# Output projection `w_out`: seven-product scheme on the first 512 tokens, with weight operands split and stored to DRAM during the input projection

A Trainium2 kernel in Tile, reviewed for correctness before it was run.

## The reference

~~~python
import math
import jax, jax.numpy as jnp
from jax import lax
import numpy as np
D_MODEL = 1024
BATCH = 1
SEQ = 1024
DEPTH = 1
CHUNK = 64
HEAD_DIM = 64
N_HEADS_A = 8
N_HEADS_B = 8
WIDTH_A = N_HEADS_A * HEAD_DIM
WIDTH_B = N_HEADS_B * HEAD_DIM
LEFT_CHUNKS = 8
BAND = (LEFT_CHUNKS + 1) * CHUNK
REL_CLIP = 256
N_REL = 2 * REL_CLIP + 1
SB_BLOCK = 128
D_FF = -(-8 * D_MODEL // (3 * 256)) * 256
IN_COLS = 3 * WIDTH_A + 3 * WIDTH_B + 2 * D_MODEL
DEEPNORM_ALPHA = (2 * DEPTH) ** 0.25
DEEPNORM_BETA = (8 * DEPTH) ** -0.25
LN_EPS = 1e-5
kernel_name = "hybrid_chunk_relbias_stickbreaking_deepnorm"
def layer_norm(x, g, b):
    xf = x.astype(jnp.float32)
    mu = jnp.mean(xf, axis=-1, keepdims=True)
    var = jnp.mean(jnp.square(xf - mu), axis=-1, keepdims=True)
    y = (xf - mu) * lax.rsqrt(var + LN_EPS) * g.astype(jnp.float32) + b.astype(jnp.float32)
    return y.astype(x.dtype)
def chunk_band_attention(q, k, v, rel_bias):
    B, S, H, dh = q.shape
    nc = S // CHUNK
    qc = q.reshape(B, nc, CHUNK, H, dh)
    pad = ((0, 0), (LEFT_CHUNKS * CHUNK, 0), (0, 0), (0, 0))
    kp = jnp.pad(k, pad).reshape(B, nc + LEFT_CHUNKS, CHUNK, H, dh)
    vp = jnp.pad(v, pad).reshape(B, nc + LEFT_CHUNKS, CHUNK, H, dh)
    kb = jnp.concatenate([kp[:, j:j + nc] for j in range(LEFT_CHUNKS + 1)], axis=2)
    vb = jnp.concatenate([vp[:, j:j + nc] for j in range(LEFT_CHUNKS + 1)], axis=2)
    scores = jnp.einsum('bcqhd,bckhd->bhcqk', qc, kb).astype(jnp.float32) / math.sqrt(dh)
    i = jnp.arange(CHUNK)[:, None]
    p = jnp.arange(BAND)[None, :]
    dist = LEFT_CHUNKS * CHUNK + i - p
    idx = jnp.clip(dist, -REL_CLIP, REL_CLIP) + REL_CLIP
    bias = rel_bias.astype(jnp.float32)[:, idx]
    valid = (jnp.arange(nc)[:, None] + jnp.arange(BAND)[None, :] // CHUNK - LEFT_CHUNKS) >= 0
    scores = scores + bias[None, :, None, :, :]
    scores = jnp.where(valid[None, None, :, None, :], scores, -jnp.inf)
    probs = jax.nn.softmax(scores, axis=-1).astype(v.dtype)
    out = jnp.einsum('bhcqk,bckhd->bcqhd', probs, vb)
    return out.reshape(B, S, H * dh)
def stick_breaking_attention(q, k, v):
    B, S, H, dh = q.shape
    nb = S // SB_BLOCK
    scale = 1.0 / math.sqrt(dh)
    qb = q.reshape(B, nb, SB_BLOCK, H, dh).transpose(1, 0, 2, 3, 4)
    key_pos = jnp.arange(S)
    def one_block(args):
        q_blk, blk = args
        z = jnp.einsum('bqhd,bshd->bhqs', q_blk, k).astype(jnp.float32) * scale
        t = blk * SB_BLOCK + jnp.arange(SB_BLOCK)
        causal = (key_pos[None, :] < t[:, None])[None, None]
        log_keep = jnp.where(causal, jax.nn.log_sigmoid(-z), 0.0)
        suffix = lax.cumsum(log_keep, axis=3, reverse=True) - log_keep
        log_w = jnp.where(causal, jax.nn.log_sigmoid(z) + suffix, -jnp.inf)
        w = jnp.exp(log_w).astype(v.dtype)
        return jnp.einsum('bhqs,bshd->bqhd', w, v)
    out = lax.map(one_block, (qb, jnp.arange(nb)))
    return out.transpose(1, 0, 2, 3, 4).reshape(B, S, H * dh)
def setup_inputs(seed: int = 0) -> dict:
    key = jax.random.key(seed)
    ks = jax.random.split(key, 16)
    D = D_MODEL
    x = jax.random.normal(ks[0], (BATCH, SEQ, D), jnp.float32)
    w_in = jax.random.normal(ks[1], (DEPTH, D, IN_COLS), jnp.float32) * D ** -0.5
    col_scale = jnp.concatenate([
        jnp.ones((2 * WIDTH_A,)), jnp.full((WIDTH_A,), DEEPNORM_BETA),
        jnp.ones((2 * WIDTH_B,)), jnp.full((WIDTH_B,), DEEPNORM_BETA),
        jnp.ones((2 * D,))]).astype(jnp.float32)
    w_in = w_in * col_scale
    b_gate = 0.01 * jax.random.normal(ks[2], (DEPTH, 2 * D), jnp.float32)
    rel_bias = 0.1 * jax.random.normal(ks[3], (DEPTH, N_HEADS_A, N_REL), jnp.float32)
    w_proj_a = jax.random.normal(ks[4], (DEPTH, WIDTH_A, D), jnp.float32) * WIDTH_A ** -0.5
    w_proj_b = jax.random.normal(ks[5], (DEPTH, WIDTH_B, D), jnp.float32) * WIDTH_B ** -0.5
    w_out = jax.random.normal(ks[6], (DEPTH, D, D), jnp.float32) * (D ** -0.5 * DEEPNORM_BETA)
    ln1_g = 1.0 + 0.02 * jax.random.normal(ks[7], (DEPTH, D), jnp.float32)
    ln1_b = 0.02 * jax.random.normal(ks[8], (DEPTH, D), jnp.float32)
    w_ffn_in = jax.random.normal(ks[9], (DEPTH, D, 2 * D_FF), jnp.float32) * D ** -0.5
    w_ffn_out = jax.random.normal(ks[10], (DEPTH, D_FF, D), jnp.float32) * (D_FF ** -0.5 * DEEPNORM_BETA)
    ln2_g = 1.0 + 0.02 * jax.random.normal(ks[11], (DEPTH, D), jnp.float32)
    ln2_b = 0.02 * jax.random.normal(ks[12], (DEPTH, D), jnp.float32)
    return {"x": x, "w_in": w_in, "b_gate": b_gate, "rel_bias": rel_bias,
            "w_proj_a": w_proj_a, "w_proj_b": w_proj_b, "w_out": w_out,
            "ln1_g": ln1_g, "ln1_b": ln1_b, "w_ffn_in": w_ffn_in,
            "w_ffn_out": w_ffn_out, "ln2_g": ln2_g, "ln2_b": ln2_b}
def reference(x, w_in, b_gate, rel_bias, w_proj_a, w_proj_b, w_out,
              ln1_g, ln1_b, w_ffn_in, w_ffn_out, ln2_g, ln2_b):
    B, S, D = x.shape
    split_pts = np.cumsum([WIDTH_A, WIDTH_A, WIDTH_A, WIDTH_B, WIDTH_B, WIDTH_B, D]).tolist()
    for l in range(DEPTH):
        h = x @ w_in[l]
        qa, ka, va, qb, kb, vb, ga, gb = jnp.split(h, split_pts, axis=-1)
        heads_a = lambda t: t.reshape(B, S, N_HEADS_A, HEAD_DIM)
        heads_b = lambda t: t.reshape(B, S, N_HEADS_B, HEAD_DIM)
        y_a = chunk_band_attention(heads_a(qa), heads_a(ka), heads_a(va), rel_bias[l]) @ w_proj_a[l]
        y_b = stick_breaking_attention(heads_b(qb), heads_b(kb), heads_b(vb)) @ w_proj_b[l]
        gate_a = jax.nn.sigmoid(ga + b_gate[l, :D])
        gate_b = jax.nn.sigmoid(gb + b_gate[l, D:])
        mix = (gate_a * y_a + gate_b * y_b) @ w_out[l]
        x = layer_norm(DEEPNORM_ALPHA * x + mix, ln1_g[l], ln1_b[l])
        gu = x @ w_ffn_in[l]
        g, u = jnp.split(gu, 2, axis=-1)
        ffn = (jax.nn.silu(g) * u) @ w_ffn_out[l]
        x = layer_norm(DEEPNORM_ALPHA * x + ffn, ln2_g[l], ln2_b[l])
    return x
_drawn_inputs = setup_inputs
def setup_inputs(seed=0):
    import zlib
    import numpy as np
    out = dict(_drawn_inputs(seed))
    spreads = {}
    factors = {'b_gate': 64.0,
     'rel_bias': 8.0,
     'w_proj_a': 3.309,
     'ln1_g': 2.749,
     'ln1_b': 2.86,
     'ln2_g': 7.991,
     'ln2_b': 8.159}
    for name, (base, spread) in spreads.items():
        noise = np.random.default_rng([zlib.crc32(name.encode()), seed]).standard_normal(out[name].shape)
        drawn = base * np.exp(spread * noise) if base else spread * noise
        out[name] = __import__('jax').numpy.asarray(drawn.astype(out[name].dtype))
    for name, factor in factors.items():
        out[name] = (out[name] * factor).astype(out[name].dtype)
    return out
~~~

## The kernel before

This version passed the check below.

Parts that the change does not touch are left out, as marked.

~~~python
from contextlib import ExitStack
import numpy as np
import concourse.bacc as _bacc
import concourse.bass as bass
import concourse.tile as tile
from concourse import bass_utils, mybir
from concourse.masks import make_identity
from concourse._compat import with_exitstack
F32 = mybir.dt.float32
F32R = mybir.dt.float32r
AF = mybir.ActivationFunctionType
ALU = mybir.AluOpType
PSUM = bass.MemoryType.PSUM
DRAM = bass.MemoryType.DRAM
P = 128
S = 1024
D = 1024
KT = D // P
DH = 64
N_PAIR = 4
N_REL = 513
D_FF = 2816
NF = D_FF // P
ALPHA = 2.0 ** 0.25
EPS = 1e-5
BIG = 1e30
HW = 512
LO, HI = slice(0, HW), slice(HW, 2 * HW)
LAG = 2
LEAD = ((6, 8, 9, 9, 10, 10, 11, 11, 12, 12, 13, 13), (7, 8, 9, 9, 10, 10, 11, 11, 12, 12, 13, 14))
FILL = (18, 18, 18, 18, 18, 18, 18, 34, 40, 40, 39, 39, 40, 38, 38, 38)
AHEAD = 8
SLOTS = dict(bw=9, pt=4, yt=3, qs=2, kh=2, kl=2, v=2, gt=3, kp=4, op=8, xt=16)
BANKS = dict(mm=2, sc=2, tr=3, pv=1)
@with_exitstack
def hybrid_trunk_kernel(ctx: ExitStack, tc, x, xt, w_first, w_v, w_in, b_gate, rel_bias, w_proj,
                        w_out, ln1_g, ln1_b, w_ffn_in, w_ffn_out, ln2_g, ln2_b, out):
    nc = tc.nc
    cst = ctx.enter_context(tc.tile_pool(name="cst", bufs=1))
    sml = ctx.enter_context(tc.tile_pool(name="sml", bufs=4))
    ps = ctx.enter_context(tc.tile_pool(name="ps", bufs=1, space=PSUM))
    dr = ctx.enter_context(tc.tile_pool(name="dr", bufs=1, space=DRAM))
    pool = ctx.enter_context(tc.tile_pool(name="slots", bufs=1))
    def slot(tag, name, dtype=F32):
        return pool.tile([P, 1024], dtype, tag=tag, name=name, bufs=SLOTS[tag])
    turn_of = {}
    def cycle(tags, name, dtype=F32):
        turn_of[tags] = turn_of.get(tags, -1) + 1
        return slot(tags[turn_of[tags] % len(tags)], name, dtype)
    QKV = ("qs", "kh", "kl", "v")
    def bank(tag, name):
        return ps.tile([P, HW], F32, tag=tag, name=name, bufs=BANKS[tag])
    def dram(name, n):
        return [dr.tile([P, 1024], F32, name=f"{name}{i}") for i in range(n)]
# ... lines 55 to 57 left out
    ident = cst.tile([P, P], F32, name="ident")
    make_identity(nc, ident)
    neghalf = cst.tile([P, 1], F32, name="neghalf")
    nc.gpsimd.memset(neghalf, -0.5)
    bg = cst.tile([P, 16], F32, name="bg")
    q_dr = [dr.tile([2 * P, S], F32, name=f"q_dr{i}") for i in range(8)]
    k_dr = [dr.tile([2 * P, S], F32, name=f"k_dr{i}") for i in range(8)]
    v_dr = [dr.tile([P, 8192], F32, name=f"v_dr{i}") for i in range(2)]
# ... lines 66 to 70 left out
    SEVEN = [(f0, f0 + 2) for f0 in (2, 6, 10, 14)]
    ORDER = (1, 2, 6, 5, 7, 3, 4)
    s_dr = [[dram(f"s_dr{g}_{hf}_", 7) for hf in range(2)] for g in range(4)]
    rel_dr = dr.tile([8, 896], F32, name="rel_dr")
    def split(dst_h, dst_l, src):
        return (nc.scalar.copy(dst_h, src),
                nc.vector.tensor_tensor(dst_l, src, dst_h.bitcast(F32), ALU.subtract))
    def mm3(acc, pairs):
        n = len(pairs)
        i = 0
# ... lines 81 to 85 left out
    def prep_left(W, nm, src, tag="op", raw="gt"):
        L = W["L"] = slot(raw, f"wL{nm}")
        dma(L, src)
        W["hl"] = split_w(L, f"wl{nm}", tag)
    def split_w(raw, nm, tag):
        h = slot(tag, f"{nm}h", F32R)
        l = slot(tag, f"{nm}l", F32R)
        split(h, l, raw)
        return h, l
    def prep_right(W, nm, src, tag, tag_a=None):
        W["R"] = slot("gt", f"wR{nm}")
        dma(W["R"], src)
        right_sums_b(W, nm, tag)
        right_sums_a(W, nm, tag_a or tag)
    def right_sums_b(W, nm, tag):
        sub = ALU.subtract
        L, R = W["L"], W["R"]
# ... lines 103 to 113 left out
    def prep_last(W, nm, tag):
        c = slot(tag, f"wc{nm}", F32R)
        split(c[:, LO], c[:, HI], W["R"][:, HI])
        W["c"] = c
    def product(acc, W, ops, p, first):
        if p == 3:
            wh, wl = W["c"][:, LO], W["c"][:, HI]
# ... lines 121 to 130 left out
    added = []
    def pair_steps(nm, W, ops, c, done, xtag="mm"):
        st = {}
        def begin(key, tag, p):
            st[key] = bank(tag, f"{key}{nm}")
            product(st[key], W, ops, p, True)
        def add(dst, src):
            added[:] = [nc.vector.tensor_tensor(dst, src, dst, ALU.add)]
        def p1():
# ... lines 140 to 167 left out
    V_AT = 5
    work.insert(V_AT, ("v",))
    N_GATE, N_SQUASHED = 5, 4
# ... lines 171 to 188 left out
    warm = cst.tile([P, 256], F32, name="warm")
# ... lines 190 to 249 left out
    def project_plain(i):
        pair = work[i][1]
        accs = {(side, half.start): bank("pv" if side and half == HI else "tr",
                                         f"plain{side}_{half.start}")
                for half in (LO, HI) for side in range(2)}
        def part(side, half, k, first, last):
            o = (k // 2 % 2) * HW + side * 2 * P + (k % 2) * P
            wh, wl = (t[:, o:o + P] for t in w0hl[k // 4])
# ... lines 258 to 263 left out
        for side in range(2):
            for k in order_k:
                part(side, HI, k, k == 0, k == KT - 1)
        def take():
            for side, (scale, d) in enumerate(((-0.125, q_dr), (1.0, k_dr))):
                h = cycle(("qs", "kl"), f"hi{side}_{i}", F32R)
# ... lines 270 to 278 left out
    def project(i):
# ... lines 280 to 307 left out
        return pair_steps(f"p{i}", Wa[i], ops_x, c, done, "pv" if i == 3 else "mm")
    v_src = [[None] * 2 for _ in range(3)]
    v_ops = {}
    def v_load():
        for n, (blk, tags) in enumerate(((0, ("gt", "gt")), (3, ("gt", "kp")), (2, ("kp", "kp")))):
            for h, tag in enumerate(tags):
                v_src[n][h] = slot(tag, f"wv{blk}_{h}")
        again = [slot("kp", "wv1_60"), cycle(QKV, "wv1_61")]
        for n, blk in ((0, 0), (2, 2), (1, 3)):
            for h in range(2):
                dma(v_src[n][h], w_v[blk, h])
        for h in range(2):
            dma(again[h], w_v[1, h])
        v_src.append(again)
    def v_prepare(p):
        put, sub = nc.vector.tensor_tensor, ALU.subtract
        v_ops[p] = []
        for h in range(2):
            X, U, Z, Y = (v_src[n][h] for n in range(4))
            hi, lo = (slot("op", f"v{s}{p}_{h}", F32R) for s in "hl")
            src = {1: X, 2: Z, 5: X, 3: U, 4: Z}.get(p)
            if src is None:
                src = Y if p == 6 else slot("gt", f"wv1_{p}{h}")
                if p == 6:
                    put(X, src, X, sub)
                    put(src, U, X, sub)
                    put(Z, Z, src, sub)
                else:
                    dma(src, w_v[1, h])
                    put(src, U, src, sub)
            split(hi, lo, src)
            v_ops[p].append((hi, lo))
    def v_steps():
        bx, by, tiles = [None] * 4, [None] * 4, {}
        def spread(ap):
            return ap.rearrange("p (n c) -> p n c", n=8)
        def tile_of(name, j):
            if (name, j) not in tiles:
                tiles[name, j] = cycle(QKV, f"vc{name}_{j}")
            o = spread(tiles[name, j])
            return o[:, :, 0:DH].bitcast(F32R), o[:, :, DH:P]
        def done(name, j, src):
            hi, lo = tile_of(name, j)
            split(hi, lo, src)
            br, t = int(name in ("12", "22")), j + 4 * int(name[0] == "2")
            dma(v_dr[br][:, t * 1024:(t + 1) * 1024], tiles[name, j])
        def step(p, following):
            accs = by if p in (2, 5, 3) else bx
            first = p in (1, 2, 5)
            def run():
                if following:
                    v_prepare(following)
                if first:
                    for j in range(4):
                        tag = ("mm", "mm", "sc", "sc")[j] if accs is by else ("tr", "tr", "tr", "pv")[j]
                        accs[j] = bank(tag, f"v{p}_{j}")
                for h in range(2):
                    for j in range(4):
                        for i in range(2):
                            kt = 2 * h + i
                            xh_, xl_ = (x[:, j * P:(j + 1) * P] for x in ops_x[p][kt])
                            wh, wl = (w[:, (LO, HI)[i]] for w in v_ops[p][h])
                            for n, (a, b) in enumerate(((xh_, wh), (xh_, wl), (xl_, wh))):
                                mm(accs[j], a, b, start=(first and kt == n == 0),
                                   stop=(kt == 3 and n == 2), skip_group_check=True)
                for j in range(4):
                    acc = spread(accs[j])
                    if p == 4:
                        done("21", j, acc)
                        continue
                    name = {1: "11", 2: "11", 6: "12", 3: "12", 5: "22", 7: "22"}[p]
                    raw = tile_of(name, j)[1]
                    if p in (1, 6, 5):
                        nc.scalar.copy(raw, acc)
                    else:
                        nc.vector.tensor_tensor(raw, acc, raw, ALU.add)
                        done(name, j, raw)
            return run
        order = (1, 2, 6, 5, 7, 3, 4)
        return [step(p, q) for p, q in zip(order, order[1:] + (None,))]
    def aside_work(i):
        if i == 2:
            small_inputs()
        if i >= len(work) - 9:
            store_proj(i - len(work) + 9)
    def run_pairs(steps, left, right, also=lambda i: None, first=2, aside=lambda i: None,
                  then=lambda: None, wide=None, then_right=None):
        n = len(steps)
        for j in range(first):
            steps[j][0]()
            steps[j][1]()
        then()
        for i in range(n):
            rest = steps[i][2:] if i < first else steps[i]
            for j, p in enumerate(rest):
                p()
                if i == wide:
                    if j == 5:
                        left(i + 1)
                    if j == 6:
                        right(i + 1)
                        left(i + 2)
                    continue
                if j == 0 and i + 1 < n and i + 1 != then_right:
                    right(i + 1)
                if j == 2 and i + 2 == then_right:
                    right(i + 2)
                if j == 1 and i + 2 < n and wide not in (i + 1, i + 2):
                    left(i + 2)
                aside(i)
            also(i)
    def begin_w(srcs, name, raw, hl, lo_eng):
        r = raw(f"wr_{name}")
        srcs = srcs if isinstance(srcs, list) else [(slice(0, 1024), srcs)]
        for cs, src in srcs:
            dma(r[:, cs], src)
        def end(tied=False):
            hi = hl(f"wh_{name}", F32R)
            lo = hl(f"wl_{name}", F32R)
            for ins in (nc.scalar.copy(hi, r),
                        lo_eng.tensor_tensor(lo, r, hi.bitcast(F32), ALU.subtract)):
                if tied:
                    tc.keep_in_program_order(ins)
            return hi, lo
        return end
    def load_w(*args):
        return begin_w(*args)()
    wp_dr = [dram(f"wp_dr{i}_", 2) for i in range(8)]
    def store_proj(i):
        br, cc = divmod(i, 4)
        take = lambda name, dtype=F32: cycle(QKV, name, dtype)
        srcs = [(cs, w_proj[2 * cc + j][:, br * HW:(br + 1) * HW])
                for j, cs in enumerate((LO, HI))]
        for d, t in zip(wp_dr[i], load_w(srcs, f"proj{i}", take, take, nc.vector)):
            dma(d, t.bitcast(F32))
    def of(tag):
        return lambda name, dtype=F32: slot(tag, name, dtype)
    def begin_gate(i, lo_eng):
        return begin_w(w_in[24 + (i % 2) * 8 + i // 2], f"g{i}", of("op"), of("op"), lo_eng)
    def gate(i, w, half_way, freed=None):
        gt = slot("gt", f"gate{i}")
        acc = [bank("mm", f"gps{i}_{hf}") for hf in range(1 if freed is None else 2)]
        def part(hf, k):
            ks = slice(k * P, (k + 1) * P)
            for j, (lw, rx) in enumerate(((w[0], xh), (w[0], xl), (w[1], xh))):
                mm(acc[hf], lw[:, ks], rx[k][:, (LO, HI)[hf]], start=(k == j == 0),
                   stop=(k == KT - 1 and j == 2))
                yield 1.0
        def take(hf):
            nc.scalar.copy(gt[:, (LO, HI)[hf]], acc[hf])
        if freed is None:
            for hf in range(2):
                if hf:
                    acc.append(bank("mm", f"gps{i}_1"))
                    half_way()
                for k in range(KT):
                    yield from part(hf, k)
                take(hf)
        else:
            half_way()
# ... lines 468 to 471 left out
            for hf in range(2):
                for k in (6, 7):
                    yield from part(hf, k)
                    if k + hf == 7:
                        freed(7)
                take(hf)
                freed(6 + 2 * hf)
        dma(g_dr[i], gt)
    def left_again(i):
        Wa[i]["L"] = slot("gt", f"wLp{i}")
        dma(Wa[i]["L"], w_in[work[i][2]])
    take = project_plain(0)
    s_sums(0)
    s_sums(1)
    left(2)
    Wa[1]["R"] = slot("gt", "wRp1")
    dma(Wa[1]["R"], w_in[work[1][3]])
    take()
    s_sums(2)
    prep_left(Wa[3], "p3", w_in[work[3][2]], raw="kp")
    right_sums_b(Wa[1], "p1", "op")
    s_sums(3)
# ... lines 494 to 500 left out
    def right_or_v(i):
# ... lines 502 to 504 left out
        else:
            right(i + 1)
    run_pairs([v_steps() if i == V_AT else project(i) for i in range(1, len(work))],
              lambda i: left(i + 1) if i > 2 else left_again(3) if i == 2 else None,
              right_or_v, first=3, then=rest_of_start, also=aside_work, wide=V_AT - 1, then_right=2)
    first_gate = 2 * N_GATE
    first_w = begin_gate(first_gate, nc.vector)()
    def load_qk(hd):
        i, h = hd["i"], hd["h"]
        n = 2 * i + h
        q, k = (d[i][h * P:(h + 1) * P] for d in (q_dr, k_dr))
        for key, part in (("qs", None), ("kh", 0), ("kl", DH)):
            t = hd[key] = slot(key, f"{key}{n}", F32R)
            if part is None:
                dma(t.bitcast(F32), q)
            else:
# ... lines 521 to 542 left out
    def rel_bias_tile(hd):
# ... lines 544 to 546 left out
        dma(braw[:, 0:640],
            bass.AP(tensor=src.tensor, offset=src.offset, ap=[[1, P], [1, 640]]))
        def end(tied=True):
            bias = hd["bias"] = slot("kp", f"bias{head}")
            ins = nc.scalar.activation(bias[:, 0:640], braw[:, 0:640][:, ::-1], AF.Copy, scale=-1.0)
# ... lines 552 to 561 left out
    def soft_block(hd, b, s):
# ... lines 563 to 565 left out
        st = sml.tile([P, 4], F32, name=f"st_{nm}", tag="st", bufs=8)
# ... lines 567 to 610 left out
    def value_steps(hd, g, wt):
# ... lines 612 to 618 left out
        for i, kb in enumerate(kbs):
# ... lines 620 to 623 left out
            def turn(kb=kb, lo_q=lo_q, hi_q=hi_q, n=n, pts=pts):
# ... lines 625 to 630 left out
                pts.append(pt)
            def mult(i=i, kb=kb, lo_q=lo_q, n=n, pts=pts):
                v = hd["v"]
                if i == 0:
# ... lines 635 to 640 left out
                if last:
# ... lines 642 to 651 left out
                    else:
# ... lines 653 to 657 left out
                        dma(other[r, gs], both[(DH, 0)[h]:(P, DH)[h], gs])
                        def add():
                            nc.gpsimd.tensor_tensor(yt[r, gs], yt[r, gs], yv[r, gs], ALU.add)
                            if h == 1 and g == 1:
# ... lines 662 to 733 left out
    def begin_y(i):
        raw = slot("op", f"yraw{i}")
        dma(raw, y_dr[i])
        return lambda cs: split_y(i, raw, cs)
    def split_y(i, raw, cs):
        if yh[i] is None:
            yh[i] = slot("xt", f"yh{i}", F32R)
# ... lines 741 to 750 left out
    fill = fill_all()
    state = dict(t=0.0, done=False)
    def fill_until(t):
        while state["t"] < t and not state["done"]:
            try:
                state["t"] += next(fill)
            except StopIteration:
                state["done"] = True
    heads = []
    for i in range(8):
        ytile = []
        def yt_of(i=i, ytile=ytile):
            if not ytile:
                ytile.append(slot("yt", f"yt{i}"))
            return ytile[0]
        for h in range(2):
            heads.append(dict(br=i // 4, h=h, n=(i % 4) * 2 + h, yt=yt_of, i=i))
    wunits, vsteps = [], []
    for hd in heads:
        for g in range(2):
            box = []
            for j in range(4):
                def unit(hd=hd, g=g, j=j, box=box):
                    if j == 0:
                        box.extend(weight_tiles(f"{'ab'[hd['br']]}{hd['n']}_{g}", g))
                    (soft_block, stick_block)[hd["br"]](hd, 4 * g + j, box[j])
                wunits.append(unit)
# ... lines 778 to 784 left out
    for hd in heads[:2]:
        load_qk(hd)
    heads[0]["end_bias"](False)
    load_v(heads[0])
    for si, (hd, g, st, box) in enumerate(vsteps):
        hidx, pos = si // nhead, si % nhead
        if hidx < 14 and pos == 8:
            load_qk(heads[hidx + 2])
            if hidx < 6:
                later.append([3, heads[hidx + 2]["end_bias"]])
        if pos == 4:
            if hidx < 15:
                load_v(heads[hidx + 1])
            else:
                next_w = begin_proj(1, 3)()
        early = hd["br"] == 0 and st == LAG - 1 and len(pend) == LAG
        if early and g == 1:
            pend.pop(0)()
        while wi < min(hidx * 8 + LEAD[hd["br"]][pos], len(wunits)):
            wunits[wi]()
            wi += 1
        if si == 0:
            goal += AHEAD
            heads[1]["end_bias"](False)
            fill_until(goal)
        if st == 0:
            steps_of[(hidx, g)] = value_steps(hd, g, box)
        turn, mult = steps_of[(hidx, g)][st]
        for item in list(later):
            item[0] -= 1
            if item[0] == 0:
                later.remove(item)
                item[1]()
        turn()
        last = goal
        goal += FILL[hidx] / nhead
        fill_until(0.5 * (last + goal))
        if early and g == 0:
            pend.pop(0)()
        pend.append(mult)
        wait = hd["br"] == 0 and st == LAG
        while len(pend) > LAG + wait:
            pend.pop(0)()
        fill_until(goal)
    for m_ in pend:
        m_()
    fill_until(1e9)
    mh, ml = [], []
    for c in range(8):
        m_slot = of("bw") if c < 4 else lambda name, dtype: cycle(QKV, name, dtype)
        mh.append(m_slot(f"mh{c}", F32R))
        ml.append(m_slot(f"ml{c}", F32R))
    acc_t = [slot(tag, f"acc{tt}") for tt, tag in enumerate(["pt"] * 4 + ["yt"] * 3 + ["bw"])]
    wo_ends, wo = [], []
    for n, c in enumerate((6, 7, 5, 4, 0, 1, 2, 3)):
        if n % 2 == 0:
            w = next_w
            if n < 6:
                next_w = begin_proj(1, (2, 0, 1)[n // 2])()
        gB = slot("kp", f"gB{c}")
        dma(gB, g_dr[2 * c + 1])
        squash(gB, c, 1)
        if c in kept:
            mA = kept[c]
        else:
            mA = slot("op", f"mA{c}")
            dma(mA, m_dr[c])
        for hf, cs in enumerate((LO, HI)):
            acc = bank("sc", f"yBps{c}_{hf}")
            mm3(acc, [(w[0][:, ks], w[1][:, ks], yh[4 + k][:, cs], yl[4 + k][:, cs])
                      for k, ks in ((k, slice((c % 2) * HW + k * P, (c % 2) * HW + (k + 1) * P))
                                    for k in range(4))])
            nc.vector.tensor_tensor(gB[:, cs], acc, gB[:, cs], ALU.mult)
            nc.vector.tensor_tensor(mA[:, cs], gB[:, cs], mA[:, cs], ALU.add)
            split(mh[c][:, cs], ml[c][:, cs], mA[:, cs])
        if wo_ends:
            wo.append(wo_ends.pop()(True))
        if 2 < n < 7:
            wo_ends.append(begin_w(w_out[(n - 3) * P:(n - 2) * P, :], f"o0_{n - 3}", of("gt"),
                                   of("xt"), nc.vector))
    def bcast(src, t):
        dma(t, bass.AP(tensor=src.tensor, offset=src.offset, ap=[[0, P], [1, D]]))
        return t
    def layer_norm(t, g, b, name, quick, done=lambda cs: None, n_st=2):
        st = sml.tile([P, 24], F32, name=f"bn_{name}", tag="bn")
        mv = sml.tile([P, 3], F32, name=f"mv_{name}", tag="mv")
        w = D // n_st
        for j in range(n_st):
            nc.vector.bn_stats(st[:, 6 * j:6 * j + 6], t[:, j * w:(j + 1) * w])
        nc.vector.bn_aggr(mv[:, 0:2], st[:, 0:6 * n_st])
        nc.vector.tensor_scalar(mv[:, 2:3], mv[:, 1:2], EPS, None, ALU.add)
        nc.gpsimd.tensor_tensor(mv[:, 2:3], mv[:, 2:3], neghalf, ALU.pow)
        nc.vector.scalar_tensor_tensor(t, t, mv[:, 0:1], g, ALU.subtract, ALU.mult)
        if quick:
            for cs in (LO, HI):
                nc.vector.scalar_tensor_tensor(t[:, cs], t[:, cs], mv[:, 2:3], b[:, cs],
                                               ALU.mult, ALU.add)
                done(cs)
        else:
            nc.scalar.activation(t, t, AF.Copy, scale=mv[:, 2:3])
            nc.gpsimd.tensor_tensor(t, t, b, ALU.add)
            done(slice(0, D))
    ops_1 = {p: [] for p in range(1, 8)}
    x1raw, x1low, ops_21 = [], [], []
    def x1_operands(hf, acc_t):
        for kt in range(4):
            tps = []
            for k in (kt, kt + 4):
                tp = bank("tr", f"x1ps{hf}_{k}")
                for j in range(4):
                    ins = tr(tp[:, j * P:(j + 1) * P],
                             acc_t[4 * hf + j][:, k * P:(k + 1) * P], ident)
                    if j == k == 0:
                        tc.keep_in_program_order(ins)
                tps.append(tp)
            if hf == 0:
                raw = slot("op", f"x1raw{kt}")
                for i in range(2):
                    o = slot("xt", f"x1A1{i}_{kt}", F32R)
                    split(o[:, LO], o[:, HI], tps[i])
                    nc.scalar.copy(raw[:, (LO, HI)[i]], tps[i])
                    ops_1[1 + i].append((o[:, LO], o[:, HI]))
                x1raw.append(raw)
            else:
                low = slot("kp", f"x1low{kt}")
                for i, (o, to) in enumerate(((cycle(QKV, f"x1A21_{kt}", F32R), ops_21),
                                             (slot("pt", f"x1A22_{kt}", F32R), ops_1[4]))):
                    split(o[:, LO], o[:, HI], tps[i])
                    nc.scalar.copy(low[:, (LO, HI)[i]], tps[i])
                    to.append((o[:, LO], o[:, HI]))
                x1low.append(low)
        if hf == 0:
            return
        put, sub = nc.vector.tensor_tensor, ALU.subtract
        def split_two(src, pa, pb, tags, kt):
            h = cycle(tags, f"x1S{pa}{pb}h_{kt}", F32R)
            l = cycle(tags, f"x1S{pa}{pb}l_{kt}", F32R)
            split(h, l, src)
            ops_1[pa].append((h[:, LO], l[:, LO]))
            ops_1[pb].append((h[:, HI], l[:, HI]))
        for kt in range(4):
            raw, low = x1raw[kt], x1low[kt]
            put(low[:, HI], low[:, LO], low[:, HI], ALU.add)
            put(low[:, LO], raw[:, LO], low[:, LO], sub)
            put(raw[:, LO], low[:, HI], raw[:, LO], sub)
            put(raw[:, HI], raw[:, HI], raw[:, LO], sub)
            split_two(raw, 6, 3, ("xt",), kt)
        for kt in range(4):
            split_two(x1low[kt], 7, 5, QKV, kt)
    for tt in range(8):
        dma(acc_t[tt], x[tt * P:(tt + 1) * P, :])
    g1 = bcast(ln1_g, slot("kp", "ln1g"))
    b1 = bcast(ln1_b, slot("kp", "ln1b"))
    Wf = [dict() for _ in range(NF)]
    def left_f(f):
        prep_left(Wf[f], f"f{f}", w_ffn_in[f], "bw" if f == 2 else "op")
    def right_f(f):
        prep_right(Wf[f], f"f{f}", w_ffn_in[NF + f], "bw")
        if f > 1:
            prep_last(Wf[f], f"f{f}", "op")
    def plain_half(half, x1, between=lambda: None):
        accs = []
        for key, tag in (("hl", "mm"), ("hr", "sc")):
            accs.append(bank(tag, f"plain{key}_{half.start}f"))
            wh, wl = Wf[0][key]
            mm3(accs[-1], [(wh[:, k * P:(k + 1) * P], wl[:, k * P:(k + 1) * P], *x1[k])
                           for k in (0, 4, 1, 5, 2, 6, 3, 7)])
            if key == "hl":
                between()
        gt0, h0 = first_h
        nc.scalar.activation(gt0[:, half], accs[0], AF.Silu)
        nc.vector.tensor_tensor(h0[:, half], accs[1], gt0[:, half], ALU.mult)
    def plain_rest():
        plain_half(HI, ops_21 + ops_1[4])
        dma(h_dr[0], first_h[1])
    def up_steps(f):
        tl = {}
        def c(name):
            if name == "12":
                if "h" not in tl:
                    tl["h"] = cycle(("yt", "yt", "yt", "bw"), f"h{f}")
                return tl["h"][:, LO]
            if "t" not in tl:
                tl["t"] = slot(("yt", "yt", "bw")[f] if f < 3 else "kp", f"gt{f}")
            return tl["t"][:, LO if name == "11" else HI]
        def done(name, acc):
            if name == "11":
                nc.scalar.activation(c("11"), c("11"), AF.Silu)
            elif name == "12":
                nc.vector.tensor_tensor(c("12"), c("12"), c("11"), ALU.mult)
            elif name == "21":
                h = tl["h"]
                nc.scalar.activation(h[:, HI], acc, AF.Silu)
                nc.vector.tensor_tensor(h[:, HI], h[:, HI], c("22"), ALU.mult)
                if f in pair_of:
                    h_tiles[f] = h
                    if f % 2:
                        pieces.extend(left_sums(f - 1))
                else:
                    dma(h_dr[f], h)
        return pair_steps(f"f{f}", Wf[f], ops_1, c, done, "pv" if f == 2 else "mm")
    pair_of = {f + d: (g, i) for g, fs in enumerate(SEVEN) for i, f in enumerate(fs)
               for d in range(2)}
    h_tiles, pieces = {}, []
    def left_sums(f):
        g, i = pair_of[f]
        a, b = h_tiles.pop(f), h_tiles.pop(f + 1)
        def out(p, src):
            def piece():
                o = slot("op", f"sl{f}_{p}", F32R)
                o4 = o.rearrange("p (t k c) -> p t k c", t=2, k=2)
                split(o4[:, :, 0, :], o4[:, :, 1, :], src.rearrange("p (t c) -> p t c", t=2))
                for hf, cs in enumerate((LO, HI)):
                    dma(s_dr[g][hf][ORDER.index(p)][:, i * HW:(i + 1) * HW],
                        o[:, cs].bitcast(F32))
            return piece
        def put(dst, in0, in1, op):
            return lambda: nc.vector.tensor_tensor(dst, in0, in1, op)
        a_lo, a_hi, b_lo, b_hi = a[:, LO], a[:, HI], b[:, LO], b[:, HI]
        return [out(1, a_lo), out(4, b_hi),
                put(b_hi, a_hi, b_hi, ALU.add), put(a_hi, a_lo, a_hi, ALU.subtract),
                out(5, b_hi), put(a_lo, b_hi, a_lo, ALU.subtract), out(2, b_lo),
                out(7, a_hi), put(b_lo, b_lo, a_lo, ALU.subtract), out(6, a_lo), out(3, b_lo)]
    def next_piece(i):
        if pieces:
            pieces.pop(0)()
    for half_k in range(2):
        if half_k == 1:
            wo = [load_w(w_out[(4 + j) * P:(5 + j) * P, :], f"o1_{j}", of("gt"), of("xt"),
                         nc.vector) for j in range(4)]
            left_f(0)
            R0 = slot("gt", "wRf0")
            dma(R0, w_ffn_in[NF])
            Wf[0]["hr"] = split_w(R0, "wrf0", "bw")
            left_f(1)
            right_f(1)
        for tt in range(8):
            ts_ = slice(tt * P, (tt + 1) * P)
            for hf, cs in enumerate((LO, HI)):
                acc = bank("mm" if hf == 0 else "sc", f"ops{half_k}_{tt}_{hf}")
                mm3(acc, [(mh[4 * half_k + j][:, ts_], ml[4 * half_k + j][:, ts_],
                           wo[j][0][:, cs], wo[j][1][:, cs]) for j in range(4)])
                nc.vector.scalar_tensor_tensor(
                    acc_t[tt][:, cs], acc_t[tt][:, cs], ALPHA if half_k == 0 else 1.0, acc,
                    ALU.mult, ALU.add)
            if half_k == 1:
                layer_norm(acc_t[tt], g1, b1, f"1_{tt}", tt % 4 >= 2)
                dma(x1_dr[tt], acc_t[tt])
                if tt == 4:
                    x1_operands(0, acc_t)
                if tt == 3:
                    left_f(2)
    first_h = []
    def second_half():
        x1_operands(1, acc_t)
        first_h.extend(slot("yt", n) for n in ("gt0", "h0"))
    plain_half(LO, ops_1[1] + ops_1[2], second_half)
    prep_last(Wf[1], "f1", "op")
    run_pairs([up_steps(f) for f in range(1, NF)], lambda i: left_f(i + 1) if i > 1 else None,
              lambda i: right_f(i + 1), first=2, aside=next_piece, then=plain_rest)
    acc_t = [slot("op", f"x1_{tt}") for tt in range(8)]
    def load_plain(f0, f1, tags):
        hs = []
        take = lambda name, dtype: cycle(tags, name, dtype)
        for f in range(f0, f1):
            hs.append(load_w(h_dr[f], f"h{f}", of("gt"), take, nc.vector) +
                      load_w(w_ffn_out[f * P:(f + 1) * P, :], f"fo{f}", of("gt"), take,
                             nc.vector))
        return hs
    def down_plain(hs, tt, evac, cuts=((0, HW), (HW, D))):
        ts_ = slice(tt * P, (tt + 1) * P)
        for n, (c0, c1) in enumerate(cuts):
            cs = slice(c0, c1)
            acc = bank(("mm", "tr", "sc")[n], f"fps{hs[0][0].name}_{tt}_{n}")[:, 0:c1 - c0]
            mm3(acc, [(hh[:, ts_], hl[:, ts_], oh[:, cs], ol[:, cs]) for hh, hl, oh, ol in hs])
            evac(acc_t[tt][:, cs], acc)
    def add_to(dst, acc):
        nc.vector.tensor_tensor(dst, acc, dst, ALU.add)
    def right_sums(g, Ws, tags):
        def take(name):
            return cycle(tags, name, F32R)
        def split_to(W, key, src, nm):
            W[key] = take(f"{nm}h"), take(f"{nm}l")
            split(*W[key], src)
        def load(f, tag, cs):
            t = slot(tag, f"wd{tag}{f}")
            for j, dst in enumerate((LO, HI)):
                dma(t[:, dst], w_ffn_out[(f + j) * P:(f + j + 1) * P, cs])
            return t
        sub = ALU.subtract
        put = nc.vector.tensor_tensor
        for f, W in zip(SEVEN[g], Ws):
            L, R = load(f, "gt", LO), load(f, "yt", HI)
            split_to(W, "12", L, f"wdl{f}")
            yield
            put(L[:, LO], R[:, LO], L[:, LO], sub)
            nc.gpsimd.tensor_tensor(R[:, LO], R[:, HI], R[:, LO], sub)
            yield
            c = W["c"] = take(f"wdc{f}")
            split(c[:, LO], c[:, HI], R[:, HI])
            yield
            put(R[:, HI], R[:, HI], L[:, LO], sub)
            put(L[:, HI], L[:, HI], R[:, HI], sub)
            yield
            split_to(W, "54", L, f"wda{f}")
# ... lines 1090 to 1092 left out
    def load_left(g, hf):
        ls = {}
        for n, p in enumerate(ORDER):
            t = ls[p] = cycle(LEFT, f"sd{g}_{hf}_{p}", F32R)
            dma(t.bitcast(F32), s_dr[g][hf][n])
        return ls
    def down_seven(g, hf, Ws, ls, between):
        bx, by = {}, {}
        key = {1: ("12", LO), 2: ("12", HI), 5: ("54", LO), 4: ("54", HI), 7: ("76", LO),
               6: ("76", HI)}
        for p in ORDER:
            for j in range(2):
                tt = 2 * hf + j
                nm = f"{g}_{tt}"
                up, lo = acc_t[tt], acc_t[tt + 4]
                if p == 1:
                    bx[j] = bank(("mm", "tr")[hf], f"dx{nm}")
                elif p in (2, 5):
                    by[j] = bank("sc" if p == 5 else ("tr", "pv")[j], f"d{'yz'[p == 5]}{nm}")
                acc = by[j] if p in (2, 5, 3) else bx[j]
                first = p in (1, 2, 5)
                for i, W in enumerate(Ws):
                    if p == 3:
                        wh, wl = W["c"][:, LO], W["c"][:, HI]
                    else:
                        wh, wl = (w[:, key[p][1]] for w in W[key[p][0]])
                    o = i * HW + j * P
                    lh, ll = ls[p][:, o:o + P], ls[p][:, o + 256:o + 256 + P]
                    for n, (a, b) in enumerate(((lh, wh), (lh, wl), (ll, wh))):
# ... lines 1122 to 1127 left out
    LEFT = ("bw",) * 4 + ("kp",) + ("bw",) * 5 + ("kp",) * 3
# ... lines 1129 to 1177 left out
def kernel(**inputs):
# ... lines 1179 to 1181 left out
    ap = {n: nc.dram_tensor(f"in_{n}_dram", a.shape, mybir.dt.from_np(a.dtype),
                            kind="ExternalInput").ap() for n, a in arrs.items()}
    o = nc.dram_tensor("out_0_dram", (1, S, D), F32, kind="ExternalOutput").ap()
# ... lines 1185 to 1190 left out
~~~

## The change

The change cuts matmuls in the `w_out` product. The first 512 tokens use a seven-product 2x2 block scheme over token quarters, contraction halves and column halves, while the last 512 tokens keep the plain three-term product. `store_wo` prepares the four weight blocks and their four sums as high and low parts during the input projection and parks them in `wo_dr`. `m_sums` forms the activation sums while the B branch is gated, and residual tiles are loaded as slots come free.

~~~diff
--- before.py
+++ after.py
@@ -389,8 +389,10 @@
         if i == 2:
             small_inputs()
         if i >= len(work) - 9:
             store_proj(i - len(work) + 9)
+            if i > 4:
+                store_wo(*divmod(i - 5, 2))
     def run_pairs(steps, left, right, also=lambda i: None, first=2, aside=lambda i: None,
                   then=lambda: None, wide=None, then_right=None):
         n = len(steps)
         for j in range(first):
@@ -431,8 +433,29 @@
             return hi, lo
         return end
     def load_w(*args):
         return begin_w(*args)()
+    wo_dr = {n: dram(f"wo_dr{n}_", 4)
+             for n in ("11", "12", "21", "22", "t1", "t2", "t3", "t4")}
+    def store_wo(kt, sums):
+        take = lambda name, dtype=F32: cycle(QKV, f"wo{name}{kt}_{sums}", dtype)
+        put, sub = nc.vector.tensor_tensor, ALU.subtract
+        a, b = take("a"), take("b")
+        for t, c in ((a, kt + 4), (b, kt)):
+            dma(t, w_out[c * P:(c + 1) * P, :])
+        names = (("11", "12"), ("21", "22"))
+        if sums:
+            put(a[:, LO], a[:, HI], a[:, LO], sub)
+            put(a[:, HI], b[:, HI], a[:, HI], sub)
+            put(b[:, HI], b[:, HI], a[:, LO], sub)
+            put(b[:, LO], b[:, LO], b[:, HI], sub)
+            names = (("t1", "t3"), ("t4", "t2"))
+        for raw, blks in zip((a, b), names):
+            hl = [take(f"{blks[0]}{q}", F32R) for q in "hl"]
+            split(*hl, raw)
+            for t, o in zip(hl, (0, 2)):
+                for n, cs in zip(blks, (LO, HI)):
+                    dma(wo_dr[n][o + kt // 2][:, (LO, HI)[kt % 2]], t[:, cs].bitcast(F32))
     wp_dr = [dram(f"wp_dr{i}_", 2) for i in range(8)]
     def store_proj(i):
         br, cc = divmod(i, 4)
         take = lambda name, dtype=F32: cycle(QKV, name, dtype)
@@ -828,15 +851,45 @@
         fill_until(goal)
     for m_ in pend:
         m_()
     fill_until(1e9)
-    mh, ml = [], []
-    for c in range(8):
-        m_slot = of("bw") if c < 4 else lambda name, dtype: cycle(QKV, name, dtype)
-        mh.append(m_slot(f"mh{c}", F32R))
-        ml.append(m_slot(f"ml{c}", F32R))
-    acc_t = [slot(tag, f"acc{tt}") for tt, tag in enumerate(["pt"] * 4 + ["yt"] * 3 + ["bw"])]
-    wo_ends, wo = [], []
+    m_high = [None] * 8
+    raw_22 = slot("pt", "m22")
+    m_first = [slot(tag, f"m1_{kt}", F32R) for kt, tag in enumerate(("yt", "yt", "yt", "pt"))]
+    m_ab = [[None] * 4 for _ in range(2)]
+    acc_t = [slot("pt", f"acc{tt}") for tt in range(2)]
+    def quarter(q):
+        return slice(q * 2 * P, (q + 1) * 2 * P)
+    def m_sums(kt, a, b):
+        put, sub = nc.vector.tensor_tensor, ALU.subtract
+        g, (q0, q1, q2, q3) = m_first[kt], (quarter(q) for q in range(4))
+        split(g[:, q2], g[:, q3], b[:, q0])
+        nc.scalar.copy(raw_22[:, quarter(kt)], b[:, q1])
+        put(b[:, q1], a[:, q1], b[:, q1], ALU.add)
+        put(a[:, q1], a[:, q0], a[:, q1], sub)
+        put(a[:, q0], b[:, q1], a[:, q0], sub)
+        put(b[:, q0], b[:, q0], a[:, q0], sub)
+        for n, t in enumerate((a, b)):
+            o = m_ab[n][kt] = slot("bw", f"m{'ab'[n]}_{kt}", F32R)
+            split(o[:, LO], o[:, HI], t[:, LO])
+    def m_op(p, kt):
+        if p in (1, 2):
+            q = 0 if p == 1 else 2
+            return m_first[kt][:, quarter(q)], m_first[kt][:, quarter(q + 1)]
+        if p == 4:
+            return tuple(t[:, quarter(kt)] for t in ops_22)
+        o, q = {6: (m_ab[0], 0), 7: (m_ab[0], 1), 3: (m_ab[1], 0), 5: (m_ab[1], 1)}[p]
+        return o[kt][:, quarter(q)], o[kt][:, quarter(q + 2)]
+    wo, m_raw = {}, {}
+    def load_wo(name, tag, js=(0, 1)):
+        tiles = wo.setdefault(name, [None] * 4)
+        for j in js:
+            for o in (j, j + 2):
+                tiles[o] = slot(tag, f"wo{name}_{o}", F32R)
+                dma(tiles[o].bitcast(F32), wo_dr[name][o])
+    def wo_op(name, kt):
+        cs = (LO, HI)[kt % 2]
+        return tuple(wo[name][kt // 2 + o][:, cs] for o in (0, 2))
     for n, c in enumerate((6, 7, 5, 4, 0, 1, 2, 3)):
         if n % 2 == 0:
             w = next_w
             if n < 6:
@@ -855,14 +908,23 @@
                       for k, ks in ((k, slice((c % 2) * HW + k * P, (c % 2) * HW + (k + 1) * P))
                                     for k in range(4))])
             nc.vector.tensor_tensor(gB[:, cs], acc, gB[:, cs], ALU.mult)
             nc.vector.tensor_tensor(mA[:, cs], gB[:, cs], mA[:, cs], ALU.add)
-            split(mh[c][:, cs], ml[c][:, cs], mA[:, cs])
-        if wo_ends:
-            wo.append(wo_ends.pop()(True))
-        if 2 < n < 7:
-            wo_ends.append(begin_w(w_out[(n - 3) * P:(n - 2) * P, :], f"o0_{n - 3}", of("gt"),
-                                   of("xt"), nc.vector))
+        m_raw[c] = mA
+        t = m_high[c] = cycle(QKV, f"mo{c}", F32R)
+        split(t[:, LO], t[:, HI], mA[:, HI])
+        if c < 4:
+            m_sums(c, m_raw[c + 4], mA)
+        else:
+            g = m_first[c - 4]
+            split(g[:, quarter(0)], g[:, quarter(1)], mA[:, quarter(0)])
+        if n in (2, 4):
+            load_wo(("11", "21")[n // 2 - 1], "xt")
+    load_wo("t2", "op")
+    for tt in range(2):
+        dma(acc_t[tt], x[tt * P:(tt + 1) * P, :])
+    load_wo("t1", "op")
+    load_wo("22", "xt")
     def bcast(src, t):
         dma(t, bass.AP(tensor=src.tensor, offset=src.offset, ap=[[0, P], [1, D]]))
         return t
     def layer_norm(t, g, b, name, quick, done=lambda cs: None, n_st=2):
@@ -930,10 +992,8 @@
             put(raw[:, HI], raw[:, HI], raw[:, LO], sub)
             split_two(raw, 6, 3, ("xt",), kt)
         for kt in range(4):
             split_two(x1low[kt], 7, 5, QKV, kt)
-    for tt in range(8):
-        dma(acc_t[tt], x[tt * P:(tt + 1) * P, :])
     g1 = bcast(ln1_g, slot("kp", "ln1g"))
     b1 = bcast(ln1_b, slot("kp", "ln1b"))
     Wf = [dict() for _ in range(NF)]
     def left_f(f):
@@ -1007,34 +1067,74 @@
                 out(7, a_hi), put(b_lo, b_lo, a_lo, ALU.subtract), out(6, a_lo), out(3, b_lo)]
     def next_piece(i):
         if pieces:
             pieces.pop(0)()
-    for half_k in range(2):
-        if half_k == 1:
-            wo = [load_w(w_out[(4 + j) * P:(5 + j) * P, :], f"o1_{j}", of("gt"), of("xt"),
-                         nc.vector) for j in range(4)]
-            left_f(0)
-            R0 = slot("gt", "wRf0")
-            dma(R0, w_ffn_in[NF])
-            Wf[0]["hr"] = split_w(R0, "wrf0", "bw")
-            left_f(1)
-            right_f(1)
-        for tt in range(8):
-            ts_ = slice(tt * P, (tt + 1) * P)
-            for hf, cs in enumerate((LO, HI)):
-                acc = bank("mm" if hf == 0 else "sc", f"ops{half_k}_{tt}_{hf}")
-                mm3(acc, [(mh[4 * half_k + j][:, ts_], ml[4 * half_k + j][:, ts_],
-                           wo[j][0][:, cs], wo[j][1][:, cs]) for j in range(4)])
-                nc.vector.scalar_tensor_tensor(
-                    acc_t[tt][:, cs], acc_t[tt][:, cs], ALPHA if half_k == 0 else 1.0, acc,
-                    ALU.mult, ALU.add)
-            if half_k == 1:
-                layer_norm(acc_t[tt], g1, b1, f"1_{tt}", tt % 4 >= 2)
-                dma(x1_dr[tt], acc_t[tt])
+    def more_acc(tag):
+        tt = len(acc_t)
+        acc_t.append(slot(tag, f"acc{tt}"))
+        dma(acc_t[tt], x[tt * P:(tt + 1) * P, :])
+    def take_in(tt, cs, acc, scale=ALPHA):
+        nc.vector.scalar_tensor_tensor(acc_t[tt][:, cs], acc_t[tt][:, cs], scale, acc,
+                                       ALU.mult, ALU.add)
+    def norm_1(tt, quick):
+        layer_norm(acc_t[tt], g1, b1, f"1_{tt}", quick)
+        dma(x1_dr[tt], acc_t[tt])
+    bx, by = {}, {}
+    for p in (1, 2, 6, 5, 3, 7, 4):
+        first = p in (1, 2, 5)
+        name = {1: "11", 2: "21", 3: "22", 4: "t4", 5: "t1", 6: "t2", 7: "t3"}[p]
+        t0, cs, scale = {1: (0, LO, ALPHA), 2: (0, LO, 1.0), 6: (0, HI, ALPHA), 5: (2, HI, ALPHA),
+                         3: (0, HI, 1.0), 7: (2, HI, 1.0), 4: (2, LO, ALPHA)}[p]
+        for j in range(2):
+            accs = by if p in (2, 5, 3) else bx
+            if first:
+                accs[j] = bank({1: "mm", 2: "sc", 5: "tr"}[p], f"ops{p}_{j}")
+            for kt in range(4):
+                lh, ll = (t[:, j * P:(j + 1) * P] for t in m_op(p, kt))
+                wh, wl = wo_op(name, kt)
+                for n, (a, b) in enumerate(((lh, wh), (lh, wl), (ll, wh))):
+                    mm(accs[j], a, b, start=(first and kt == n == 0), stop=(kt == 3 and n == 2),
+                       skip_group_check=True)
+            take_in(t0 + j, cs, accs[j], scale)
+            if p in (3, 4):
+                norm_1(t0 + j, False)
+        if p == 2:
+            ops_22 = [slot("yt", f"m22{q}", F32R) for q in "hl"]
+            split(*ops_22, raw_22)
+            for _ in range(2):
+                more_acc("pt")
+        elif p == 6:
+            load_wo("t3", "op")
+        elif p == 5:
+            load_wo("t4", "op")
+            load_wo("12", "xt")
+        elif p == 3:
+            for tag in ("yt", "yt", "yt", "bw"):
+                more_acc(tag)
+    left_f(0)
+    R0 = slot("gt", "wRf0")
+    dma(R0, w_ffn_in[NF])
+    Wf[0]["hr"] = split_w(R0, "wrf0", "bw")
+    left_f(1)
+    right_f(1)
+    for hf, cs in enumerate((LO, HI)):
+        for tt in range(4, 8):
+            acc = bank(("mm", "sc")[hf], f"ops{tt}_{hf}")
+            o = (tt - 4) * P
+            pairs = []
+            for blk in range(2):
+                for kt in range(4):
+                    t = m_high[(kt + 4, kt)[blk]]
+                    pairs.append((t[:, o:o + P], t[:, HW + o:HW + o + P],
+                                  *wo_op(f"{blk + 1}{hf + 1}", kt)))
+            mm3(acc, pairs)
+            take_in(tt, cs, acc)
+            if hf == 1:
+                norm_1(tt, tt > 5)
                 if tt == 4:
                     x1_operands(0, acc_t)
-                if tt == 3:
-                    left_f(2)
+        if hf == 0:
+            left_f(2)
     first_h = []
     def second_half():
         x1_operands(1, acc_t)
         first_h.extend(slot("yt", n) for n in ("gt0", "h0"))
~~~

## The check

The check is the build for the chip, then a run in the instruction-level simulator with its race detector on. The run must end, and the outputs must be finite and agree with the reference within bounds. The ways it can end:

A. it passes
B. a data race: two accesses to the same memory (SBUF, PSUM or DRAM) that nothing orders, a PSUM bank conflict among them
C. a semaphore race: a wait that different increments can meet, or an increment or clear that is not ordered with a wait and can change what the wait sees
D. deadlock or hang: instructions wait on each other for ever, whether the build finds the cycle, the simulator stops, or the run times out
E. NaN or inf turns up in an output or on the way
F. wrong values: finite, but they differ from the reference by more than the check allows
G. a read of memory that was never written or still holds another tile's data, or an access out of bounds
H. the build refuses the kernel: no space, an operand or instruction that the hardware rules do not allow, or a check of the builder such as low-precision accumulation
I. the chip stops the program with an error

## The review, before the run

**Algebra.** Block 1 of the contraction is k-tiles 4–7 in all three places: `((a, kt + 4), (b, kt))`, `m_sums(c, m_raw[c + 4], mA)` and `m_high[(kt + 4, kt)[blk]]`.
- `m_sums` gives S1=A21+A22 (b,q1), S3=A11−A21 (a,q1), S2=S1−A11 (a,q0) and S4=A12−S2 (b,q0).
- `store_wo` gives T1=B12−B11, T3=B22−B12, T2=B22−T1, and t4=B21−T2, so P4 is added.
- `bx` accumulates P1, +P6, +P7, +P4. `by` holds P2 first, then P5+P3.
- The evacuations give C11=P1+P2, C12=P1+P6+P5+P3, C22=P5+(P1+P6+P7) and C21=P1+P6+P7+P4. Expanded, all four are right.
- ALPHA is applied exactly once per output half: p1, p6, p5 and p4 carry it; p2, p3 and p7 carry 1.0.
- `norm_1` runs after p3 (tiles 0,1) and p4 (tiles 2,3), when both halves are complete.

**In-place sums.** A11 is split in iteration c≥4, before `m_sums` overwrites it. A12 is split and A22 copied to `raw_22` before the `put` calls. `m_high` reads only `mA[:, HI]`, which the sums never touch.

**Coverage of `wo_dr`.** `divmod(i - 5, 2)` needs i=5..12. `work` should hold 8 q/k pairs, one v and `N_GATE`=5 gate pairs, so 14 entries and 13 steps. The FILL budget agrees: 472+8=480 = 6 remaining gates × 48 + 8 projections × 24. So `i > 4` is redundant, all eight calls happen, and every half of all 32 DRAM tiles is written. With 13 entries, (3,1) would be missing.

**PSUM.** `bx` takes 2 "mm" banks, P2 takes 2 "sc", P5/P3 take 2 of 3 "tr". Each accumulator owns a bank. Only p in (1,2,5) start a group. By the Trainium skill's "PSUM — Partial Sum Buffer", later matmuls without the first flag then add. Evacuating a partial and continuing is the pattern `v_steps` already uses. The scheduler orders each read against the next write.

**Slots.**
- xt (16): yh/yl[4..7]=8, "11"+"21"=8. "22" and "12" reuse the yh/yl space. The second half has hf outermost, so "11"/"21" are dead before `x1_operands(0)` wants 8.
- op (8): t2+t1=8; t3 follows t2 after p6, t4 follows t1 after p5. `left_f(0)`, `left_f(1)` and four x1raw total 8.
- pt (4): m_first[3], raw_22, acc0, acc1. acc2/3 replace the first two once p2 and the `ops_22` split are done.
- yt (3): m_first[0..2], then two `ops_22` tiles, then acc4–6. Two of those loads wait for p4, but p7 and p4 do not depend on them.
- bw (9): 8 `m_ab` + acc7. Afterwards acc7, wRf0 and the f1/f2 weights, as before.
- QKV (8): eight `m_high`. `store_wo` takes six cycled tiles, at most two per tag, none waiting on later code. 48 extra turns keep the phase modulo 4.

**Least trust: `op` during the B-branch loop.** `m_raw[4..7]` now stay live. If `begin_proj` and the kept tiles also sit in `op`, n=4 holds w0 (2), w1 (2) and four mA tiles, which is 8, and mA0 is the ninth. w0 is released after the c=1 matmuls. Those need only `sc` banks and `gB` in kp (4), since the evacuation `gB[:, cs], acc, gB[:, cs]` does not touch mA0. Then mA0 and mA1 take w0's two slots and `m_sums(0)` frees more. There is no cycle.

**Other checks.** The bank names `ops5_0` and `ops5_1` occur twice. The passing version already repeats `wLp3` across two tags. float32r tiles go to DRAM and back through `bitcast(F32)`, as `wp_dr` and `s_dr` do. Reads of `m_first`, `raw_22` and `ops_22` cover only written columns. No on-chip tag grows. The extra fp32 additions are of the kind already used for the FFN.

Chances: A 86%, B 1%, C 1%, D 5%, E 1%, F 2%, G 2%, H 2%, I 0%.
Forecast: A

## The result

The version passed the check.

## An earlier try

An earlier version of this change deadlocked:

~~~text
DeadlockException: Deadlock detected!
Tile x1A22_0_8245 (needed by I-8249, InstTensorCopy from kernel.py::76) is waiting for a slot of tag 'pt' of pool 'slots' (bufs=4); all of that tag's slots are held by acc4_7758, acc5_7760, acc6_7762, acc7_7764.
Tile x1ps1_3_8290 (needed by I-8291, InstMatmult from kernel.py::957) is waiting for a slot of tag 'tr' of pool 'ps' (bufs=3); all of that tag's slots are held by x1ps1_4_8238, x1ps1_5_8257, x1ps1_6_8276.
Tile wRf3_8611 (needed by I-8612, InstDMACopy from kernel.py::97) is waiting for a slot of tag 'gt' of pool 'slots' (bufs=3); all of that tag's slots are held by wLf2_7978, wLf3_8549, wRf2_8516.
Tile wlf3h_8551 (needed by I-8553, InstTensorCopy from kernel.py::76) is waiting for a slot of tag 'op' of pool 'slots' (bufs=8); all of that tag's slots are held by wcf1_8386, wcf2_8532, wlf0h_7842, wlf0l_7843, x1raw0_8031, x1raw1_8050, x1raw2_8069, x1raw3_8088.
If the tiles on a line above must be live at the same time, raise bufs= for their tag or give some of them another tag.
  line 1284, in kernel: with tile.TileContext(nc) as tc:
~~~

From that version to this one:

~~~diff
--- before.py
+++ after.py
@@ -847,22 +847,22 @@
         pend.append(mult)
         wait = hd["br"] == 0 and st == LAG
         while len(pend) > LAG + wait:
             pend.pop(0)()
         fill_until(goal)
     for m_ in pend:
         m_()
     fill_until(1e9)
     m_high = [None] * 8
-    raw_22 = slot("bw", "m22")
-    m_first = [slot("pt", f"m1_{kt}", F32R) for kt in range(4)]
+    raw_22 = slot("pt", "m22")
+    m_first = [slot(tag, f"m1_{kt}", F32R) for kt, tag in enumerate(("yt", "yt", "yt", "pt"))]
     m_ab = [[None] * 4 for _ in range(2)]
-    acc_t = [slot("yt", f"acc{tt}") for tt in range(3)]
+    acc_t = [slot("pt", f"acc{tt}") for tt in range(2)]
     def quarter(q):
         return slice(q * 2 * P, (q + 1) * 2 * P)
     def m_sums(kt, a, b):
         put, sub = nc.vector.tensor_tensor, ALU.subtract
         g, (q0, q1, q2, q3) = m_first[kt], (quarter(q) for q in range(4))
         split(g[:, q2], g[:, q3], b[:, q0])
         nc.scalar.copy(raw_22[:, quarter(kt)], b[:, q1])
         put(b[:, q1], a[:, q1], b[:, q1], ALU.add)
         put(a[:, q1], a[:, q0], a[:, q1], sub)
@@ -914,19 +914,19 @@
         split(t[:, LO], t[:, HI], mA[:, HI])
         if c < 4:
             m_sums(c, m_raw[c + 4], mA)
         else:
             g = m_first[c - 4]
             split(g[:, quarter(0)], g[:, quarter(1)], mA[:, quarter(0)])
         if n in (2, 4):
             load_wo(("11", "21")[n // 2 - 1], "xt")
     load_wo("t2", "op")
-    for tt in range(3):
+    for tt in range(2):
         dma(acc_t[tt], x[tt * P:(tt + 1) * P, :])
     load_wo("t1", "op")
     load_wo("22", "xt")
     def bcast(src, t):
         dma(t, bass.AP(tensor=src.tensor, offset=src.offset, ap=[[0, P], [1, D]]))
         return t
     def layer_norm(t, g, b, name, quick, done=lambda cs: None, n_st=2):
         st = sml.tile([P, 24], F32, name=f"bn_{name}", tag="bn")
         mv = sml.tile([P, 3], F32, name=f"mv_{name}", tag="mv")
@@ -1092,29 +1092,30 @@
                 lh, ll = (t[:, j * P:(j + 1) * P] for t in m_op(p, kt))
                 wh, wl = wo_op(name, kt)
                 for n, (a, b) in enumerate(((lh, wh), (lh, wl), (ll, wh))):
                     mm(accs[j], a, b, start=(first and kt == n == 0), stop=(kt == 3 and n == 2),
                        skip_group_check=True)
             take_in(t0 + j, cs, accs[j], scale)
             if p in (3, 4):
                 norm_1(t0 + j, False)
         if p == 2:
-            ops_22 = [slot("pt", f"m22{q}", F32R) for q in "hl"]
+            ops_22 = [slot("yt", f"m22{q}", F32R) for q in "hl"]
             split(*ops_22, raw_22)
-            more_acc("bw")
+            for _ in range(2):
+                more_acc("pt")
         elif p == 6:
             load_wo("t3", "op")
         elif p == 5:
             load_wo("t4", "op")
             load_wo("12", "xt")
         elif p == 3:
-            for _ in range(4):
-                more_acc("pt")
+            for tag in ("yt", "yt", "yt", "bw"):
+                more_acc(tag)
     left_f(0)
     R0 = slot("gt", "wRf0")
     dma(R0, w_ffn_in[NF])
     Wf[0]["hr"] = split_w(R0, "wrf0", "bw")
     left_f(1)
     right_f(1)
     for hf, cs in enumerate((LO, HI)):
         for tt in range(4, 8):
             acc = bank(("mm", "sc")[hf], f"ops{tt}_{hf}")
~~~

## Which parts matter

Each of these was run through the same check:

- the change without its part at lines 393 to 393 (from `def run_pairs(steps, left, right, also=lambda i: None, first=2, aside=`) of the kernel before: produced NaN or inf ("NonfiniteError: wo_dr11_0_333 has 131072 nan elements, 100%")

## Why

**Which slots the residual tiles take (an earlier try decides this).** `x1_operands(1, acc_t)` writes four tiles with `slot("pt", f"x1A22_{kt}", F32R)` while it transposes acc4 to acc7. The four holders of `pt` then must not be acc4 to acc7.

The earlier try called `more_acc("pt")` four times after p 3, so acc4 to acc7 filled all four `pt` slots. In code order those writes come first. The transposes and the x1A22 writes alternate later, over kt.
- For kt 0 to 2, banks x1ps1_4, x1ps1_5 and x1ps1_6 must be split into x1A22_0 to x1A22_2. The `pt` slots those need are held.
- Those three are all of `tr=3`, so x1ps1_3, of kt 3, gets no bank.
- acc4 to acc7 are freed only after the kt 3 transposes read them, which closes the cycle. The `gt` and `op` lines of the message concern later FFN weights and are backed up behind it.

In this version `pt` ends up with acc0 to acc3: acc0 and acc1 directly, acc2 and acc3 through two `more_acc("pt")`. Their last reads are the transposes of `x1_operands(0, acc_t)`, which do not need x1A22. acc4 to acc6 sit in `yt` and acc7 in `bw`. The next `yt` tiles, `gt0` and `h0`, are first written only after `x1_operands(1, acc_t)`. This is again the kernel before's `["pt"] * 4 + ["yt"] * 3 + ["bw"]`.

**Slots within the seven products.** m_first[0..2] in `yt` are dead after P2, so the two `ops_22` tiles fit. acc2 and acc3 take the slots of m_first[3] and `raw_22`, and are needed first at p 5. After p 3, acc4 to acc6 want three `yt` slots while P4 still reads `ops_22`. Two of them wait for P4, which comes later in the code, but P7 and P4 read nothing from those tiles.

**The stored weights.** `store_wo(*divmod(i - 5, 2))` is the only writer of `wo_dr`. Without it the simulator reported "wo_dr11_0_333 has 131072 nan elements, 100%".

`load_wo` reads all eight names and all four tiles of each. The pass therefore shows that all eight calls happen, for i from 5 to 12, which needs `len(work)` to be 14. With 13 entries the call (3, 1) would be missing and the second halves of some sum tiles would stay unwritten (not run).

**The sums in place.** In `m_sums`, `split(g[:, q2], g[:, q3], b[:, q0])` and the copy into `raw_22` come before the `put` calls that overwrite those quarters. A11 is split in the iterations with c of 4 or more. Moving either split after the sums would give finite wrong numbers (not run).

**Signs and scales.** t4 is stored as B21 − T2, so P4 is added. Each output half gets ALPHA once: at p 1, 6, 5 and 4. P2, P3 and P7 use 1.0. `norm_1` runs after p 3 for tiles 0 and 1, and after p 4 for tiles 2 and 3, when both halves are complete.

**Accumulators.** `bx` is evacuated after P1, P6 and P7 and then accumulated into further. `start` is set only for p in (1, 2, 5), and each accumulator has its own bank. As the Trainium skill's "PSUM — Partial Sum Buffer" says, later matmuls without the first flag add where the written-bit is set, and a synchronised read in mid-group is allowed.

**Not settled.** No run isolates the signs, the scales or the mid-group reads; only the whole passes. Neither the numerical margin nor the gain in time is shown. Some of the code that shares `op` and `QKV` is left out, so slack in those tags is known only from the pass.

## On a chip

The pass does not show the rounding of the float32r products on silicon or the gain in time; nothing shown covers either. Reading a partial sum in mid-group and accumulating on is supported for trn2 by the PSUM skill page, provided the reads are synchronised as the race detector found here.

## The review in hindsight

The forecast was right. The parts that carried it were the expansion of the seven products with their scales, the count of `store_wo` calls against 14 entries of `work`, and slot counts per tag. The run without the `store_wo` call confirms that the coverage of `wo_dr` mattered, and the pass confirms the count.

There is one real gap, in the place where an earlier try deadlocked. The `pt` line stops at acc2 and acc3, which "replace the first two once p2 and the `ops_22` split are done". It never asks what wants `pt` next. `slot("pt", f"x1A22_{kt}", F32R)` wants four slots in the middle of reading acc4 to acc7, so the answer depends on acc4 to acc7 not filling that tag. The same holds for `yt`, where `gt0` and `h0` follow. The `xt` line did look ahead to `x1_operands(0)`, so the method was there but was not applied to every tag.

The place named as least trusted, `op` during the B-branch loop, held. The deadlock shown is in neither that loop nor, at its root, that tag.

## What to carry to other kernels

When a change moves long-lived tiles between tags, follow each tag past the edited lines to its next user, and check that the holders' last reads do not depend, directly or through other full tags, on that user's first write. A stage that reads all its input tiles until its last step and writes its results into the same tag along the way can block when the inputs fill that tag; here three stuck PSUM banks closed the cycle. For data parked in DRAM by a trip-indexed call, count the trips against every tile and half that is read later, since one missing call leaves unwritten memory.
